# MLA rotary step moved between ScalarE and VectorE, page-row register loads hoisted on the sync queue, and the park wait placed before the first query loop

A Trainium2 kernel in raw Bass, reviewed for correctness before it was run.

## The reference

~~~python
import jax, jax.numpy as jnp
from jax import lax
import numpy as np
D_MODEL = 2048
BATCH = 1
SEQ = 512
DEPTH = 1
DEC_BATCH = 8
DEC_SEQ = 4
PAST_LEN = 2048
PAGE_SIZE = 128
EPS = 1e-6
D_RNN = D_MODEL // 2
LRU_BLOCKS = 16
LRU_BLOCK_W = D_RNN // LRU_BLOCKS
CONV_W = 4
LRU_C = 8.0
MLA_HEADS = 16
Q_LORA = D_MODEL // 4
KV_LORA = D_MODEL // 8
NOPE_DIM = 128
ROPE_DIM = 64
V_DIM = 128
ROPE_THETA = 10000.0
Q_BLOCK = 128
MEM_TOKENS = 256
MEM_HEADS = 4
MEM_HEAD_DIM = D_MODEL // 8
N_BRANCH = 3
PEER_HEADS = 8
PEER_KEYS = 128
PEER_EXPERTS = PEER_KEYS * PEER_KEYS
PEER_KEY_DIM = 128
PEER_TOPK = 16
PEER_BLOCK = 128
kernel_name = "hybrid_rglru_mla_mem_peer_step"
def rmsnorm(x, g):
    xf = x.astype(jnp.float32)
    y = xf * lax.rsqrt(jnp.mean(xf * xf, axis=-1, keepdims=True) + EPS)
    return (y * g.astype(jnp.float32)).astype(x.dtype)
def rope(x, pos):
    half = ROPE_DIM // 2
    inv = ROPE_THETA ** (-jnp.arange(half, dtype=jnp.float32) / half)
    ang = pos.astype(jnp.float32)[:, None] * inv[None, :]
    ang = ang.reshape((ang.shape[0],) + (1,) * (x.ndim - 3) + (half,))
    cos, sin = jnp.cos(ang).astype(x.dtype), jnp.sin(ang).astype(x.dtype)
    x1, x2 = x[..., :half], x[..., half:]
    return jnp.concatenate([x1 * cos - x2 * sin, x1 * sin + x2 * cos], axis=-1)
def causal_conv(xr, conv0, conv_w, conv_b):
    s = xr.shape[1]
    xcat = jnp.concatenate([conv0.astype(xr.dtype), xr], axis=1)
    out = conv_b + sum(xcat[:, k:k + s] * conv_w[k] for k in range(CONV_W))
    return out, xcat[:, s:]
def rglru(xc, h0, w_rec_a, b_rec_a, w_rec_x, b_rec_x, lru_lambda):
    b, s, _ = xc.shape
    xf = xc.astype(jnp.float32)
    xb = xf.reshape(b, s, LRU_BLOCKS, LRU_BLOCK_W)
    r = jax.nn.sigmoid(jnp.einsum('bsni,nij->bsnj', xb, w_rec_a.astype(jnp.float32)).reshape(b, s, D_RNN) + b_rec_a.astype(jnp.float32))
    i = jax.nn.sigmoid(jnp.einsum('bsni,nij->bsnj', xb, w_rec_x.astype(jnp.float32)).reshape(b, s, D_RNN) + b_rec_x.astype(jnp.float32))
    log_a = -LRU_C * r * jax.nn.softplus(-lru_lambda.astype(jnp.float32))
    a = jnp.exp(log_a)
    u = jnp.sqrt(-jnp.expm1(2.0 * log_a)) * (i * xf)
    def step(h, au):
        a_t, u_t = au
        h = a_t * h + u_t
        return h, h
    h_last, hs = lax.scan(step, h0.astype(jnp.float32), (jnp.swapaxes(a, 0, 1), jnp.swapaxes(u, 0, 1)))
    return jnp.swapaxes(hs, 0, 1).astype(xc.dtype), h_last.astype(xc.dtype)
def mla_attend(q_abs, q_pe, ckv, kpe, q_pos, k_pos):
    scale = (NOPE_DIM + ROPE_DIM) ** -0.5
    def one_block(blk):
        qa, qp, pos = blk
        s = (jnp.einsum('bqhc,bkc->bhqk', qa, ckv).astype(jnp.float32)
             + jnp.einsum('bqhr,bkr->bhqk', qp, kpe).astype(jnp.float32)) * scale
        s = jnp.where(k_pos[None, :] <= pos[:, None], s, -jnp.inf)
        p = jax.nn.softmax(s, axis=-1).astype(ckv.dtype)
        return jnp.einsum('bhqk,bkc->bqhc', p, ckv)
    b, sq = q_abs.shape[:2]
    if sq > Q_BLOCK and sq % Q_BLOCK == 0:
        nb = sq // Q_BLOCK
        def split(t):
            return jnp.moveaxis(t.reshape((b, nb, Q_BLOCK) + t.shape[2:]), 1, 0)
        o = lax.map(one_block, (split(q_abs), split(q_pe), q_pos.reshape(nb, Q_BLOCK)))
        return jnp.moveaxis(o, 0, 1).reshape(q_abs.shape)
    return one_block((q_abs, q_pe, q_pos))
def mem_attend(q, k, v):
    s = jnp.einsum('bshd,bmhd->bhsm', q, k).astype(jnp.float32) * (MEM_HEAD_DIM ** -0.5)
    p = jax.nn.softmax(s, axis=-1).astype(v.dtype)
    return jnp.einsum('bhsm,bmhd->bshd', p, v)
def peer(h, w_peer_query, peer_sub_keys, peer_u, peer_v):
    shp = h.shape
    h2 = h.reshape(-1, D_MODEL)
    t = h2.shape[0]
    nb = -(-t // PEER_BLOCK)
    hp = jnp.pad(h2, ((0, nb * PEER_BLOCK - t), (0, 0))).reshape(nb, PEER_BLOCK, D_MODEL)
    def one_block(hb):
        tb = hb.shape[0]
        q = jnp.einsum('td,dhpk->thpk', hb, w_peer_query)
        s = jnp.einsum('thpk,hpnk->thpn', q, peer_sub_keys).astype(jnp.float32)
        s1, i1 = lax.top_k(s[:, :, 0], PEER_TOPK)
        s2, i2 = lax.top_k(s[:, :, 1], PEER_TOPK)
        cand = (s1[..., :, None] + s2[..., None, :]).reshape(tb, PEER_HEADS, PEER_TOPK * PEER_TOPK)
        cidx = (i1[..., :, None] * PEER_KEYS + i2[..., None, :]).reshape(tb, PEER_HEADS, PEER_TOPK * PEER_TOPK)
        top, sel = lax.top_k(cand, PEER_TOPK)
        idx = jnp.take_along_axis(cidx, sel, axis=-1)
        w = jax.nn.softmax(top, axis=-1)
        act = jax.nn.gelu(jnp.einsum('thkd,td->thk', peer_u[idx], hb).astype(jnp.float32))
        return jnp.einsum('thk,thkd->td', (w * act).astype(hb.dtype), peer_v[idx])
    out = lax.map(one_block, hp)
    return out.reshape(-1, D_MODEL)[:t].reshape(shp)
def hybrid_layer(x, mem_k, mem_v, h0, conv0, ckv_past, krope_past,
                 g_mix, w_in, conv_w, conv_b, w_rec_a, b_rec_a, w_rec_x, b_rec_x, lru_lambda, w_o_lru,
                 g_q_a, w_q_b, g_kv_a, w_kv_b, w_o_mla, w_o_mem, w_out,
                 g_ffn, w_peer_query, peer_sub_keys, peer_u, peer_v, g_final):
    b, s, _ = x.shape
    p_len = ckv_past.shape[1]
    h = rmsnorm(x, g_mix)
    proj = h @ w_in
    offsets = np.cumsum([D_RNN, D_RNN, Q_LORA, KV_LORA + ROPE_DIM, MEM_HEADS * MEM_HEAD_DIM]).tolist()
    xr, gr, qa, kva, qm, gates = jnp.split(proj, offsets, axis=-1)
    xc, conv_last = causal_conv(xr, conv0, conv_w, conv_b)
    y_lru, h_last = rglru(xc, h0, w_rec_a, b_rec_a, w_rec_x, b_rec_x, lru_lambda)
    y_lru = y_lru * jax.nn.gelu(gr)
    q_pos = p_len + jnp.arange(s)
    q = jnp.einsum('bsc,chd->bshd', rmsnorm(qa, g_q_a), w_q_b)
    q_nope, q_pe = q[..., :NOPE_DIM], rope(q[..., NOPE_DIM:], q_pos)
    ckv_new = rmsnorm(kva[..., :KV_LORA], g_kv_a)
    krope_new = rope(kva[..., KV_LORA:], q_pos)
    ckv_all = jnp.concatenate([ckv_past.astype(x.dtype), ckv_new], axis=1)
    krope_all = jnp.concatenate([krope_past.astype(x.dtype), krope_new], axis=1)
    k_pos = jnp.arange(p_len + s)
    q_abs = jnp.einsum('bshn,chn->bshc', q_nope, w_kv_b[..., :NOPE_DIM])
    o_lat = mla_attend(q_abs, q_pe, ckv_all, krope_all, q_pos, k_pos)
    o_mla = jnp.einsum('bshc,chv->bshv', o_lat, w_kv_b[..., NOPE_DIM:]).reshape(b, s, MLA_HEADS * V_DIM)
    o_mem = mem_attend(qm.reshape(b, s, MEM_HEADS, MEM_HEAD_DIM), mem_k, mem_v).reshape(b, s, MEM_HEADS * MEM_HEAD_DIM)
    g_l, g_a, g_m = jnp.split(jax.nn.sigmoid(gates), N_BRANCH, axis=-1)
    merged = g_l * (y_lru @ w_o_lru) + g_a * (o_mla @ w_o_mla) + g_m * (o_mem @ w_o_mem)
    x = x + merged @ w_out
    x = x + peer(rmsnorm(x, g_ffn), w_peer_query, peer_sub_keys, peer_u, peer_v)
    return rmsnorm(x, g_final), ckv_new, krope_new, h_last, conv_last
def setup_inputs(seed: int = 0) -> dict:
    key = jax.random.key(seed)
    ks = jax.random.split(key, 40)
    f32 = jnp.float32
    def nrm(k, shape, scale):
        return jax.random.normal(k, shape, f32) * scale
    def gain(k, d):
        return 1.0 + 0.01 * jax.random.normal(k, (d,), f32)
    n_pages = PAST_LEN // PAGE_SIZE
    n_used = DEC_BATCH * n_pages
    n_pool = n_used + (n_used + 3) // 4
    page_table = jax.random.permutation(ks[0], n_pool)[:n_used].reshape(DEC_BATCH, n_pages).astype(jnp.int32)
    in_width = 2 * D_RNN + Q_LORA + KV_LORA + ROPE_DIM + MEM_HEADS * MEM_HEAD_DIM + N_BRANCH * D_MODEL
    a_c = jax.random.uniform(ks[1], (D_RNN,), f32, minval=0.9, maxval=0.999)
    p_a = a_c ** (1.0 / LRU_C)
    lru_lambda = jnp.log(p_a) - jnp.log1p(-p_a)
    return {
        'x_prompt': nrm(ks[2], (BATCH, SEQ, D_MODEL), 1.0),
        'x_sample': nrm(ks[3], (DEC_BATCH, DEC_SEQ, D_MODEL), 1.0),
        'cache_mla_ckv': nrm(ks[4], (n_pool, PAGE_SIZE, KV_LORA), 1.0),
        'cache_mla_krope': nrm(ks[5], (n_pool, PAGE_SIZE, ROPE_DIM), 1.0),
        'cache_mem_k': nrm(ks[6], (DEC_BATCH, MEM_TOKENS, MEM_HEADS, MEM_HEAD_DIM), 1.0),
        'cache_mem_v': nrm(ks[7], (DEC_BATCH, MEM_TOKENS, MEM_HEADS, MEM_HEAD_DIM), 1.0),
        'state_lru_h': nrm(ks[8], (DEC_BATCH, D_RNN), 0.5),
        'state_lru_conv': nrm(ks[9], (DEC_BATCH, CONV_W - 1, D_RNN), 1.0),
        'page_table': page_table,
        'mem_prompt': nrm(ks[10], (BATCH, MEM_TOKENS, D_MODEL), 1.0),
        'g_mix': gain(ks[11], D_MODEL),
        'w_in': nrm(ks[12], (D_MODEL, in_width), D_MODEL ** -0.5),
        'conv_w': nrm(ks[13], (CONV_W, D_RNN), CONV_W ** -0.5),
        'conv_b': nrm(ks[14], (D_RNN,), 0.01),
        'w_rec_a': nrm(ks[15], (LRU_BLOCKS, LRU_BLOCK_W, LRU_BLOCK_W), LRU_BLOCK_W ** -0.5),
        'b_rec_a': nrm(ks[16], (D_RNN,), 0.01),
        'w_rec_x': nrm(ks[17], (LRU_BLOCKS, LRU_BLOCK_W, LRU_BLOCK_W), LRU_BLOCK_W ** -0.5),
        'b_rec_x': nrm(ks[18], (D_RNN,), 0.01),
        'lru_lambda': lru_lambda,
        'w_o_lru': nrm(ks[19], (D_RNN, D_MODEL), D_RNN ** -0.5),
        'g_q_a': gain(ks[20], Q_LORA),
        'w_q_b': nrm(ks[21], (Q_LORA, MLA_HEADS, NOPE_DIM + ROPE_DIM), Q_LORA ** -0.5),
        'g_kv_a': gain(ks[22], KV_LORA),
        'w_kv_b': nrm(ks[23], (KV_LORA, MLA_HEADS, NOPE_DIM + V_DIM), KV_LORA ** -0.5),
        'w_o_mla': nrm(ks[24], (MLA_HEADS * V_DIM, D_MODEL), (MLA_HEADS * V_DIM) ** -0.5),
        'g_mem': gain(ks[25], D_MODEL),
        'w_mem_k': nrm(ks[26], (D_MODEL, MEM_HEADS, MEM_HEAD_DIM), D_MODEL ** -0.5),
        'w_mem_v': nrm(ks[27], (D_MODEL, MEM_HEADS, MEM_HEAD_DIM), D_MODEL ** -0.5),
        'w_o_mem': nrm(ks[28], (MEM_HEADS * MEM_HEAD_DIM, D_MODEL), (MEM_HEADS * MEM_HEAD_DIM) ** -0.5),
        'w_out': nrm(ks[29], (D_MODEL, D_MODEL), D_MODEL ** -0.5),
        'g_ffn': gain(ks[30], D_MODEL),
        'w_peer_query': nrm(ks[31], (D_MODEL, PEER_HEADS, 2, PEER_KEY_DIM), D_MODEL ** -0.5),
        'peer_sub_keys': nrm(ks[32], (PEER_HEADS, 2, PEER_KEYS, PEER_KEY_DIM), PEER_KEY_DIM ** -0.5),
        'peer_u': nrm(ks[33], (PEER_EXPERTS, D_MODEL), D_MODEL ** -0.5),
        'peer_v': nrm(ks[34], (PEER_EXPERTS, D_MODEL), PEER_HEADS ** -0.5),
        'g_final': gain(ks[35], D_MODEL),
    }
def reference(x_prompt, x_sample, cache_mla_ckv, cache_mla_krope, cache_mem_k, cache_mem_v,
              state_lru_h, state_lru_conv, page_table, mem_prompt,
              g_mix, w_in, conv_w, conv_b, w_rec_a, b_rec_a, w_rec_x, b_rec_x, lru_lambda, w_o_lru,
              g_q_a, w_q_b, g_kv_a, w_kv_b, w_o_mla, g_mem, w_mem_k, w_mem_v, w_o_mem, w_out,
              g_ffn, w_peer_query, peer_sub_keys, peer_u, peer_v, g_final):
    weights = (g_mix, w_in, conv_w, conv_b, w_rec_a, b_rec_a, w_rec_x, b_rec_x, lru_lambda, w_o_lru,
               g_q_a, w_q_b, g_kv_a, w_kv_b, w_o_mla, w_o_mem, w_out,
               g_ffn, w_peer_query, peer_sub_keys, peer_u, peer_v, g_final)
    dt = x_prompt.dtype
    b = x_prompt.shape[0]
    mn = rmsnorm(mem_prompt, g_mem)
    mem_k_prompt = jnp.einsum('bmd,dhk->bmhk', mn, w_mem_k)
    mem_v_prompt = jnp.einsum('bmd,dhk->bmhk', mn, w_mem_v)
    y_prompt, ckv_prompt, krope_prompt, lru_h_prompt, lru_conv_prompt = hybrid_layer(
        x_prompt, mem_k_prompt, mem_v_prompt,
        jnp.zeros((b, D_RNN), dt), jnp.zeros((b, CONV_W - 1, D_RNN), dt),
        jnp.zeros((b, 0, KV_LORA), dt), jnp.zeros((b, 0, ROPE_DIM), dt), *weights)
    db = x_sample.shape[0]
    ckv_past = cache_mla_ckv[page_table].reshape(db, -1, KV_LORA)
    krope_past = cache_mla_krope[page_table].reshape(db, -1, ROPE_DIM)
    y_sample, ckv_sample, krope_sample, lru_h_sample, lru_conv_sample = hybrid_layer(
        x_sample, cache_mem_k, cache_mem_v, state_lru_h, state_lru_conv, ckv_past, krope_past, *weights)
    return (y_prompt, y_sample, ckv_prompt, krope_prompt, mem_k_prompt, mem_v_prompt,
            lru_h_prompt, lru_conv_prompt, ckv_sample, krope_sample, lru_h_sample, lru_conv_sample)
_drawn_inputs = setup_inputs
def setup_inputs(seed=0):
    import zlib
    import numpy as np
    out = dict(_drawn_inputs(seed))
    spreads = {}
    factors = {'g_mix': 4.391,
     'b_rec_a': 41.909,
     'b_rec_x': 30.55,
     'g_q_a': 8.0,
     'g_kv_a': 6.3,
     'g_mem': 15.282,
     'g_ffn': 12.156,
     'g_final': 33.813,
     'conv_b': 4.848}
    for name, (base, spread) in spreads.items():
        noise = np.random.default_rng([zlib.crc32(name.encode()), seed]).standard_normal(out[name].shape)
        drawn = base * np.exp(spread * noise) if base else spread * noise
        out[name] = __import__('jax').numpy.asarray(drawn.astype(out[name].dtype))
    for name, factor in factors.items():
        out[name] = (out[name] * factor).astype(out[name].dtype)
    return out
~~~

## The kernel before

This version passed the check below.

Parts that the change does not touch are left out, as marked.

~~~python
from contextlib import ExitStack
import numpy as np
import concourse.bass as bass
from concourse import mybir
F32 = mybir.dt.float32
U32 = mybir.dt.uint32
I32 = mybir.dt.int32
ALU = mybir.AluOpType
ACT = mybir.ActivationFunctionType
AX = mybir.AxisListType
ds = bass.ds
P = 128
D = 2048
SETUP = 16 * 12
KD = D // P
SEQ = 512
NB = 8
NS = 4
SAMP = NB * NS
T = SEQ + SAMP
HALF = T // 2
NRNN = 8
MLA_H = 16
ROPE = 64
PAGES = 16
PAST = PAGES * P
PAIRED = NB // 2
KSLOTS, VSLOTS = 5, 8
MEM = 256
MEM_H = 4
PH = 8
TOPK = 16
EPS = 1e-6
MLA_SCALE = (128 + 64) ** -0.5
MEM_SCALE = 256 ** -0.5
GELU_A = 0.044715
GELU_S = 0.7978845608028654
SLOT = 2048
NROWS = 4
DENSE = 2
EXPERTS = 128 * 128
TILES = {3: 128, 4: 32, 2: 128, 0: 128, 1: 128}
A_TILES, B_TILES = (3, 4), (0, 1, 2)
A_LO, A_N, B_N = 3 * P, P + SAMP, 3 * P
PAIRS = (3, 4, 2, 0, 1)
JOBS = (("u", 3), ("u", 4), ("v", 3), ("v", 4), ("u", 2), ("v", 2), ("v", 0), ("v", 1))
FINAL = (3, 4, 2, 0, 1)
HELD = 88
AHEAD = 48
CHUNK = 32
NBUF = 5
SIX = 126
WRING = 3
RING = 5
TILE = 2048
GR, QM, QA, CKV, KROPE, XR, NPROJ = 0, 8, 16, 20, 22, 23, 31
HT = 0
PROJ = HT + KD * T
OMLA = PROJ + (NPROJ + 1) * T
RINGAT = OMLA + KD * T
SCR = RINGAT + RING * SLOT
NSCR = 7032
ARENA = SCR + NSCR
MN = OMLA
MEMK = MN + KD * MEM
MEMV = MEMK + 8 * MEM
PROJ_ORDER = [XR + c for c in range(8)] + [GR + c for c in range(8)] + [QA, QA + 1, QA + 2, QA + 3, CKV, CKV + 1, KROPE] + [QM + c for c in range(8)]
def proj_pair(n):
    return n % 3 if n < 16 else (n + 1) % 2
class Count:
    def __init__(self, sem):
        self.sem, self.base, self.k, self.i, self.per = sem, 0, 0, None, 0
    def value(self):
        n = self.base + self.k
        return n if self.i is None else self.i * self.per + n
    def up(self, eng, ins):
        self.k += 1
        ins.then_inc(self.sem, 1)
        eng.wait_ge(self.sem, self.value())
    def enter(self, i, per):
        self.base += self.k
# ... lines 82 to 104 left out
CACHE_ORDER = ["cache_k0"] + [f"cache_{x}" for b in range(NB - 1) for x in (f"k{b + 1}", f"v{b}")] + [f"cache_v{NB - 1}"]
# ... lines 106 to 120 left out
PLAN = plan_stream()
U_TILES = 128
STAGES = (("mla_v", 2), ("merge_a", 80), ("out_a", 16), ("query_a", 16), ("merge_b", 80), ("out_b", 16), ("query_b", 16), ("dense", U_TILES))
FIRST, WEIGHTS = {}, 0
# ... lines 125 to 133 left out
def build(nc, A, O):
    with ExitStack() as ctx:
        def sb(name, shape, dt=F32):
            return ctx.enter_context(nc.sbuf_tensor(name, shape, dt))
        def sem(name):
            return ctx.enter_context(nc.semaphore(name))
# ... lines 140 to 144 left out
        psum = ctx.enter_context(nc.psum_tensor("psum", [P, 8, 512], F32))
# ... lines 146 to 152 left out
        NVEC = pos
# ... lines 154 to 160 left out
        def region(off, *shape):
# ... lines 162 to 167 left out
            return r
        def halves(ap):
            return ap.rearrange("p (a b) -> p a b", a=2)
        hT = region(HT, KD, T)
# ... lines 172 to 177 left out
        VALUES = RINGAT + KSLOTS * 1536
# ... lines 179 to 182 left out
        SOFT = VALUES + VSLOTS * 1024
# ... lines 184 to 191 left out
        W = SEQ + NB * 5
        T1, T2, T3, RA, RU = (region(S0 + 2048 + 576 + n * W, W) for n in range(5))
        LOUT = S0 + 2048 + 576 + 5 * W
# ... lines 195 to 218 left out
        qpe = region(X0 + 4 * T + 2048, NB, 64)[0:ROPE]
        ropt = region(S0 + 1024 + 2048 + 2048, T)
        assert S0 + 1024 + 2048 + 2048 + T <= SCR + NSCR and X0 + 4 * T + 2048 + 512 <= OMLA
        spT = region(X0, 17, P)
# ... lines 223 to 249 left out
        TK = SCR + 2304 + 2 * D
# ... lines 251 to 266 left out
        BK = PROJ + 3 * D
# ... lines 268 to 280 left out
        BX = 3 * D
# ... lines 282 to 291 left out
        IDX = {3: idx_3, 4: idx_4, 0: idx_b[:, 0, :], 1: idx_b[:, 1, :], 2: idx_b[:, 2, :]}
        WT = {3: w_a[:, 0, :], 4: w_a[:, 1, :], 0: w_b[:, 0, :], 1: w_b[:, 1, :], 2: w_b[:, 2, :]}
        FIN = {3: lone, 4: x1_s, 0: x1_b[:, 0, :], 1: x1_b[:, 1, :], 2: x1_b[:, 2, :]}
        products = nc.dram_tensor("products", (DENSE * P * EXPERTS, 1), F32, kind="Internal").ap()
        product_cols = products.rearrange("(t p e) o -> p t (e o)", t=DENSE, p=P)
        x1_park = nc.dram_tensor("x1_park", (A_N, D), F32, kind="Internal").ap()
        hf4_park = nc.dram_tensor("hf4_park", (SAMP, D), F32, kind="Internal").ap()
# ... lines 299 to 304 left out
        def gate(M, j):
            if M < 16:
                return region(SCR + (3 * (M % 2) + j) * A_N, A_N)
            at_ = 12 if j == 2 else 6 * (M % 2) + 3 * j
            return hT[:, at_:at_ + 3, A_LO:SEQ]
        def merge_bank(M, k):
            return psum[:, 2 + 3 * (M % 2) + k, 0:A_N if M < 16 else B_N]
        def gate_bank(M, j):
            return psum[:, (3 * M + j) % 2, 0:A_N if M < 16 else B_N]
        def pair(n):
            return psum[:, 2 * n:2 * n + 2, 0:HALF]
        S = {}
# ... lines 317 to 324 left out
        def _(sp_):
            eng = sp_
            for k in range(4):
                eng.dma_start(hT[:, 4 * k:4 * k + 4, :], A["x_cols"][:, 4 * k:4 * k + 4, :]).then_inc(s(f"x_landed{k}"), 16)
            def tile(name, j, i, src, n=TILE):
                g = PLAN[name]
                if i is None:
                    eng.wait_ge(ring_used, RING + g["free"][j])
                else:
                    eng.wait_ge(ring_used, i * g["per"] + (RING + g["base"] + j + 1 - g["per"] + g["slack"]))
                eng.dma_start(slots[g["slots"][j]][:, 0:n], src).then_inc(ring_landed[g["slots"][j]], 16)
            for n in range(NPROJ):
                tile(f"proj{n}", 0, None, A["w_proj"][PROJ_ORDER[n]])
            for j in range(8):
                tile(f"mem_k{j}", 0, None, A["w_mem_k"][j])
            for j in range(8):
                tile(f"mem_v{j}", 0, None, A["w_mem_v"][j])
            for name in CACHE_ORDER:
                tile(name, 0, None, A["mem_kT" if name[6] == "k" else "mem_v"][int(name[7:])])
            with eng.Fori(0, 4) as i:
                for j in range(4):
                    src = A["w_mla_a" if j % 2 == 0 else "w_mla_b"][ds(i * 2 + j // 2, 1)].squeeze(0)
                    tile("mla", j, i, src, TILE if j % 2 == 0 else 1024)
            eng.wait_ge(s("pages_ready"), 1)
            eng.wait_ge(ring_used, PLAN["end"]["base"] + RING)
            for n in range(4 * PAIRED):
                c = 2 * n + 1
                if c >= KSLOTS:
                    eng.wait_ge(s("keys_used"), (c - KSLOTS) // 2 + 1)
                at_ = (2 * (n // 4) + 1) * PAGES + 4 * (n % 4)
                for j in range(4):
                    row = eng.value_load(page_rows[0:1, at_ + j:at_ + j + 1], min_val=0, max_val=(N_POOL - 1) * P)
                    eng.dma_start(key_slots[c % KSLOTS][:, j, :], A["pool_keys"][ds(row, P)]).then_inc(ring_landed[3 + n % 2], 16)
            eng.wait_ge(s("keys_used"), 4 * PAIRED)
            def weights(stage, i, src):
                n = FIRST[stage] + i
                if n >= WRING:
                    eng.wait_ge(s("w_used"), n - WRING + 1)
                eng.dma_start(w_slots[n % WRING], src).then_inc(ring_landed[n % WRING], 16)
            for i in range(2):
                weights("mla_v", i, A["w_mla_v"][i])
            for i in range(80):
                weights("merge_a", i, A["w_merge"][i])
            for i in range(16):
                weights("out_a", i, A["w_out"][i])
            for i in range(16):
                weights("query_a", i, A["w_query"][i])
            for i in range(80):
                weights("merge_b", i, A["w_merge"][i])
            for i in range(16):
                weights("out_b", i, A["w_out"][i])
            for i in range(16):
                weights("query_b", i, A["w_query"][i])
            for n in range(U_TILES):
                weights("dense", n, A["u_cols"][n])
            for turn, t in enumerate(FINAL):
                eng.wait_ge(s("y_done"), turn + 1)
                n = TILES[t]
                eng.dma_start(O["y_tok"][t * P:t * P + n, :], FIN[t][0:n]).then_inc(s("y_stored"), 16)
            eng.wait_ge(s("y_stored"), 80)
        first_row, c = {}, 0
        for job in JOBS:
# ... lines 387 to 389 left out
        V_ROWS = len(v_rows)
# ... lines 391 to 404 left out
        def _(pool):
# ... lines 406 to 411 left out
            def even_keys(n):
# ... lines 413 to 416 left out
                for j in range(4):
                    pg = 2 * (n // 4) * PAGES + 4 * (n % 4) + j
                    pool.indirect_dma_start(key_slots[c % KSLOTS][:, j, :], None, A["pool_keys"],
                                            bass.IndirectOffsetOnAxis(ap=page_rows[:, pg:pg + 1], axis=0))\
                        .then_inc(s(f"keys_in{n % 3}"), 16)
            def pair_values(pair_):
                for c in range(8 * pair_, 8 * pair_ + 8):
# ... lines 424 to 426 left out
                    G = 4 * (2 * pair_ + e) + g
# ... lines 428 to 439 left out
            for table, t in JOBS:
# ... lines 441 to 451 left out
                for r in range(n):
                    c = first_row[table, t] + r
                    row, landed, _n = place(c)
                    if table == "u" and t != 4 and r % 32 == 0:
                        pool.wait_ge(s("idx_ready"), idx_count(t, r))
# ... lines 457 to 463 left out
                    pool.sem_inc(s("turn"), 1)
                    pool.indirect_dma_start(row, None, A[table],
                                            bass.IndirectOffsetOnAxis(ap=idx[:, r:r + 1], axis=0))\
                        .then_inc(landed, 16)
# ... lines 468 to 489 left out
        def _(pe):
# ... lines 491 to 525 left out
            def lru_gates(c):
# ... lines 527 to 529 left out
                cols(pair(2), bd[:, c, :], proj[:, XR + c, :], True, True)
                cols(pair(3), bd[:, 8 + c, :], proj[:, XR + c, :], True, True).then_inc(s("gates_ready"), 1)
            for n in range(16):
                project(n)
# ... lines 534 to 554 left out
            pe.wait_ge(s("gate_tanh"), 16)
            cols(pair(3), swap, proj[:, KROPE, :], True, True).then_inc(s("krope_swapped"), 1)
            pe.wait_ge(s("mem_normed"), KD)
            pe.wait_ge(s("proj_stored"), 30 + RING)
# ... lines 559 to 644 left out
            def query(n, m):
                wa = use("mla", 2 * (n % 2), n // 2)
                for k in range(4):
                    last = cols(pair((0, 1, 3)[m]), wa[:, (4 * m + k) * P:(4 * m + k + 1) * P], proj[:, QA + k, :],
                                k == 0, k == 3)
                last.then_inc(s("q_ready"), 1)
            pe.wait_ge(s("mla_out"), 1)
            query(0, 0)
# ... lines 653 to 655 left out
            for n in range(8):
# ... lines 657 to 677 left out
                if n >= 1:
                    pe.wait_ge(s("q_turned"), n * 3)
                for e in range(2):
                    for c in range(2):
# ... lines 682 to 699 left out
                pe.wait_ge(s("kv_stored"), n * 2 + 1)
                pe.wait_ge(s("q_turned"), n * 3 + 2)
                for u in range(8):
                    e, t = u // 4, u % 4
# ... lines 704 to 942 left out
        def _(act):
# ... lines 944 to 948 left out
            act.dma_start(newmask[:, 0:PAIRED * SAMP], A["newmask"]).then_inc(s("setup_landed"), 16)
            act.dma_start(pages[:, :], A["pages"].broadcast_to([P, NB * PAGES])).then_inc(s("setup_landed"), 16)
            act.dma_start(group_pages, A["group_pages"]).then_inc(s("setup_landed"), 16)
            act.dma_start(cos, A["cos"]).then_inc(s("setup_landed"), 16)
            act.dma_start(sin, A["sin"]).then_inc(s("setup_landed"), 16)
            act.dma_start(bd, A["w_rec"]).then_inc(s("setup_landed"), 16)
            act.dma_start(mn, A["mem_cols"]).then_inc(s("setup_landed"), 16)
# ... lines 956 to 979 left out
            def conv_input(c):
# ... lines 981 to 983 left out
                else:
                    act.wait_ge(s("xp_zeroed"), 1)
                a_(xp[:, 3:], proj[:, XR + c, 0:SEQ], ACT.Copy).then_inc(s("xp_copied"), 1)
            act.wait_ge(s("setup_landed"), SETUP)
            act.wait_ge(s("x_summed"), KD)
# ... lines 989 to 994 left out
            def lru(c):
# ... lines 996 to 999 left out
                else:
                    act.wait_ge(s("mem_normed"), KD)
                a_(halves(T1[:, 0:T]), pair(2), ACT.Tanh, bias=v("b_a", c, 1), scale=0.5).then_inc(s("gate_tanh"), 1)
                a_(halves(T2[:, 0:T]), pair(3), ACT.Tanh, bias=v("b_x", c, 1), scale=0.5).then_inc(s("gate_tanh"), 1)
                act.wait_ge(s("lru_z"), c + 1)
                a_(RA[:, 0:SEQ], T1[:, 0:SEQ], ACT.Exp, scale=-1.0).then_inc(s("lru_a"), 1)
# ... lines 1006 to 1027 left out
            for c in range(8):
                act.wait_ge(ring_used, 32 + c + RING)
                a_(memk[:, c, :], psum[:, c % 2, 0:MEM], ACT.Copy).then_inc(s("memk_stored"), 1)
            act.wait_ge(s("lru_done"), NRNN)
            act.wait_ge(s("clast_done"), 2)
# ... lines 1033 to 1038 left out
            for n in range(2):
                act.wait_ge(ring_used, 43 + 4 * n + RING)
                for m in range(2):
                    a_(memv[:, m, n * 512:(n + 1) * 512], psum[:, 2 * n + m, :], ACT.Copy).then_inc(s("memv_stored"), 1)
            act.wait_ge(s("memv_stored"), 4)
            act.wait_ge(s("memk_stored"), 8)
# ... lines 1045 to 1058 left out
            def keep_probs(u):
                act.wait_ge(s("mem_turned"), u + 1)
                if u % 4 == 0 and u >= 4:
                    act.wait_ge(s("mem_pv"), 2 * (u // 4))
                a_(mpT[:, :, (u % 4) * P:(u % 4 + 1) * P], psum[:, 2, 0:256].rearrange("p (m n) -> p m n", m=2), ACT.Copy).then_inc(s("mem_pT"), 1)
            mem_exp(0)
            mem_exp(1)
            cache_exp(0)
            for b in range(NB):
                keep_probs(2 * b)
                keep_probs(2 * b + 1)
                if b < NB - 1:
                    mem_exp(2 * b + 2)
                act.wait_ge(s("smem_turned"), b + 1)
                if b >= 1:
                    act.wait_ge(ring_used, cache_used(f"cache_v{b - 1}"))
                a_(sp_T, psum[:, 7, 0:256].rearrange("p (m n) -> p m n", m=2), ACT.Copy).then_inc(s("smem_pT"), 1)
                if b < NB - 1:
                    mem_exp(2 * b + 3)
                    cache_exp(b + 1)
            act.wait_ge(s("stored"), 96)
            act.wait_ge(s("smem_out"), 2)
            with act.Fori(0, 4) as i:
                for e2 in range(2):
                    n = i * 2 + e2
                    for m in range(2):
                        act.wait_ge(s("q_ready"), n * 3 + m + 1)
                        a_(halves(qn[:, m, :]), pair(m), ACT.Copy).then_inc(s("q_stored"), 1)
                    act.wait_ge(s("kv_ready"), n * 2 + 1)
                    a_(kn, psum[:, 0:2, :], ACT.Copy).then_inc(s("kv_stored"), 1)
                    act.wait_ge(s("q_ready"), n * 3 + 3)
                    for b in range(4):
                        a_(halves(ropt)[32 * b:32 * b + 32], pair(3)[32 * (b ^ 1):32 * (b ^ 1) + 32], ACT.Copy)
                    a_(halves(qraw), pair(3), ACT.Copy).then_inc(s("q_stored"), 1)
                    act.wait_ge(s("kv_ready"), n * 2 + 2)
                    a_(vv.rearrange("p (a b) n -> p a (b n)", a=2), psum[:, 2:4, :], ACT.Copy).then_inc(s("kv_stored"), 1)
                    for u in range(8 + 3):
                        if u < 8:
                            t = u % 4
                            act.wait_ge(s("mla_max"), n * 8 + u + 1)
                            if u >= 4:
                                act.wait_ge(s("mla_turned"), n * 8 + u - 3)
                            exp(pbuf[:, u % 4, 0:(t + 1) * P], psum[:, u % 4, 0:(t + 1) * P], v("nm", u % 4, 1), MLA_SCALE,
                                v("sum", u % 4, 1), s("mla_exp"))
                        if u >= 3:
                            q = u - 3
                            t = q % 4
                            act.wait_ge(s("mla_turned"), n * 8 + q + 1)
                            if q == 4:
                                act.wait_ge(s("mla_pv"), n * 2 + 1)
                            a_(pT[:, 0:t + 1, t * P:(t + 1) * P],
                               psum[:, 5 + q % 2, 0:(t + 1) * P].rearrange("p (j n) -> p j n", n=P), ACT.Copy).then_inc(s("mla_pT"), 1)
            act.wait_ge(s("ckvn_turned"), 1)
            a_(ckvn, psum[0:SAMP, 5, 0:256], ACT.Copy).then_inc(s("ckvn_stored"), 1)
            for p in range(PAIRED):
                act.wait_ge(s("smla_max"), p + 1)
                for g in range(6):
                    if g < 4:
                        exp(sp[:, 512 * g:512 * (g + 1)].rearrange("p (j a t) -> p a j t", j=4, a=4),
                            psum[:, g, :].rearrange("p (a j t) -> p a j t", a=4, j=4), v("nm", 0, 1), MLA_SCALE, v("sum", g, 1), s("smla_exp"))
# ... lines 1119 to 1122 left out
                    if 1 <= g < 5:
                        a_(spT[:, 4 * g - 4:4 * g, :], psum[:, 5 + (g - 1) % 2, :].rearrange("p (j n) -> p j n", j=4), ACT.Copy).then_inc(s("smla_pT"), 1)
                    elif g == 5:
                        a_(spT[0:SAMP, 16, :], psum[0:SAMP, 5, 0:P], ACT.Copy).then_inc(s("smla_pT"), 1)
            act.wait_ge(s("omla_done"), 1)
            act.dma_start(x1_3, A["x_tok"][A_LO:SEQ, :]).then_inc(s("x_tok_landed"), 16)
# ... lines 1129 to 1132 left out
            def gates(M):
                for j, after in enumerate((1, 2, 4)):
                    act.wait_ge(s("w_used"), merge_tile(M) + after)
                    if j == 0 and M >= 2:
# ... lines 1137 to 1142 left out
            def norm_root(name, t, turn):
                act.wait_ge(s(name + "_inv"), turn + 1)
                r = v("s", t, 1)[0:TILES[t]]
                a_(r, r, ACT.Sqrt).then_inc(s(name + "_rms"), 1)
            for M in range(16):
                gates(M)
            act.wait_ge(s("w_used"), FIRST["out_a"])
            act.dma_start(keysT_a, A["keysT"]).then_inc(s("keys_landed"), 16)
            def keep_turned(u, bank, n, out):
                act.wait_ge(s("x1_turned"), u + 1)
                r = out.shape[2]
                for j in range(4):
                    ins = a_(out[:, 4 * n + j, :], psum[:, bank, j * P:j * P + r], ACT.Copy, scale=v("g_ffn_col", 4 * n + j, 1))
                ins.then_inc(s("hfT_stored"), 1)
            for u in range(8):
                lo, r = (u % 2) * P, (P, SAMP)[u % 2]
                keep_turned(u, u % 4, u // 2, hfT_a[:, :, lo:lo + r])
            act.wait_ge(s("x1_stored"), 7)
            square("ffn", 3, lone, x1_3)
            act.wait_ge(s("x1_stored"), 8)
            square("ffn", 4, hf_4[0:SAMP], x1_4[0:SAMP])
            norm_root("ffn", 3, 0)
            norm_root("ffn", 4, 1)
            act.dma_start(x1_park[0:P], x1_3).then_inc(s("parked"), 16)
            act.dma_start(x1_park[P:A_N], x1_4[0:SAMP]).then_inc(s("parked"), 16)
            act.wait_ge(s("hf_done"), 2)
            act.dma_start(hf4_park, hf_4[0:SAMP]).then_inc(s("parked"), 16)
            for u in range(17):
                if u < 16:
                    act.wait_ge(s("w_used"), FIRST["query_a"] + u + 1)
                    if u >= 2:
                        act.wait_ge(s("scored"), u - 1)
                    a_(qT_a[u % 2], psum[:, 5 + u % 2, 0:A_N], ACT.Copy).then_inc(s("qT_stored"), 1)
                if u >= 1:
                    act.wait_ge(s("scored"), u)
                    if u == 1:
                        act.wait_ge(s("parked"), 48)
                    a_(scores_s[0:SAMP, u - 1, :], psum[0:SAMP, (3, 4)[(u - 1) % 2], 0:P], ACT.Copy).then_inc(s("scores_kept"), 1)
            def gelu_tanh(turn, x):
                act.wait_ge(s("gelu_in"), turn + 1)
                a_(x, x, ACT.Tanh, scale=GELU_S).then_inc(s("gelu_tanh"), 1)
            for M in range(16, 32):
                gates(M)
                if M == 24:
                    act.wait_ge(s("top_shifted"), 1)
                    a_(w_a, w_a, ACT.Exp).then_inc(s("top_exp"), 1)
                if M == 26:
                    gelu_tanh(0, atmp_3)
                if M == 29:
                    gelu_tanh(1, atmp_s)
            act.wait_ge(s("w_used"), FIRST["out_b"])
            act.wait_ge(s("merge_step"), 160)
            for t in B_TILES:
                act.dma_start(x1_b[:, t, :], A["x_tok"][t * P:(t + 1) * P, :]).then_inc(s("x_tok_landed"), 16)
            act.dma_start(gain_b, A["g_ffn"].broadcast_to([P, D])).then_inc(s("gain_landed"), 16)
            act.dma_start(keysT_b, A["keysT"]).then_inc(s("keys_landed"), 16)
            for u in range(12):
                n, t = u // 3, u % 3
                keep_turned(8 + u, 6 + u % 2, n, hfT_b[:, :, t * P:(t + 1) * P])
            for turn, t in enumerate((2, 0, 1)):
                square("ffn", t, hf_b[:, t, :], x1_b[:, t, :])
            for turn, t in enumerate((2, 0, 1)):
                norm_root("ffn", t, 2 + turn)
            act.dma_start(x1_s[0:SAMP], x1_park[P:A_N]).then_inc(s("x_tok_landed"), 16)
            for u in range(17):
                if u < 16:
                    act.wait_ge(s("w_used"), FIRST["query_b"] + u + 1)
                    if u >= 2:
                        act.wait_ge(s("scored"), 16 + u - 1)
                    a_(qT_b[:, u % 2, :], psum[:, u % 2, 0:B_N], ACT.Copy).then_inc(s("qT_stored"), 1)
                if u >= 1:
                    act.wait_ge(s("scored"), 16 + u)
                    for t in range(2):
                        a_(kept_scores(t, u - 1), psum[:, 4 + (u - 1) % 2, t * P:(t + 1) * P], ACT.Copy).then_inc(s("scores_kept"), 1)
            for b in range(32):
                g = b % 2
# ... lines 1219 to 1221 left out
                for t in range(DENSE):
                    a_(product_buf[:, g, t, :], psum[:, 4 + DENSE * g + t, :], ACT.Copy, scale=v("s", t, 1)).then_inc(s("products_copied"), 1)
                act.wait_ge(s("products_copied"), DENSE * (b + 1))
                act.dma_start(product_cols[:, :, 512 * b:512 * b + 512], product_buf[:, g]).then_inc(s(f"products_stored{g}"), 16)
# ... lines 1226 to 1247 left out
        def _(dve):
            V = nc.vector
            own = Count(s("dve_step"))
            def do(ins):
                own.up(dve, ins)
            V.memset(ones[:, :], 1.0).then_inc(s("ones_set"), 1)
            dve.sem_inc(ring_used, RING)
# ... lines 1255 to 1267 left out
            dve.wait_ge(s("x_summed"), KD)
            V.tensor_scalar(halves(x_scale), pair(3), 1.0 / D, EPS, ALU.mult, ALU.add).then_inc(s("x_inv"), 1)
            dve.wait_ge(s("x_inv"), 1)
            V.reciprocal(x_scale, x_scale).then_inc(s("x_inv"), 1)
# ... lines 1272 to 1274 left out
            do(V.tensor_copy(pages[:, :].bitcast(F32), pages[:, :]))
            V.tensor_scalar(page_rows, pages[:, :].bitcast(F32), 128.0, v("lane"), ALU.mult, ALU.add).then_inc(s("pages_ready"), 1)
            do(V.memset(xp[:, 0:3], 0.0))
            dve.wait_ge(s("x_rms"), 1)
            dve.sem_inc(s("xp_zeroed"), 1)
            def keep_proj(n):
                dve.wait_ge(ring_used, n + 1 + RING)
                V.tensor_tensor(halves(proj[:, PROJ_ORDER[n], :]), pair(proj_pair(n)), halves(x_scale), ALU.mult).then_inc(s("proj_stored"), 1)
            dve.wait_ge(s("lam_exp"), 1)
            do(V.tensor_scalar(v("s"), v("e"), 2.0, None, ALU.add))
# ... lines 1285 to 1297 left out
            def conv(c):
# ... lines 1299 to 1310 left out
                for k in range(1, 4):
                    ins = V.scalar_tensor_tensor(x[:, 0:SEQ], xp[:, k:k + SEQ], v("conv_w", 8 * k + c, 1), x[:, 0:SEQ], ALU.mult, ALU.add)
                    if k < 3:
                        do(ins)
                    else:
                        ins.then_inc(s("conv_done"), 1)
            RAs = RA[:, SEQ:].rearrange("p (b q) -> p b q", b=NB)
            RUs = RU[:, SEQ:].rearrange("p (b q) -> p b q", b=NB)
# ... lines 1319 to 1358 left out
            dve.wait_ge(s("proj_stored"), 23 + RING)
            norm("qa", pair(2), halves(qa_scale), 4, 512, lambda k: halves(proj[:, QA + k, :]), "g_q")
            norm("kv", pair(3), halves(kv_scale), 2, 256, lambda k: halves(proj[:, CKV + k, :]), "g_kv")
            keep_proj(28)
            lru(6)
# ... lines 1364 to 1367 left out
            dve.wait_ge(s("qa_normed"), 4)
            V.tensor_tensor(halves(part_sq[0]), pair(3), halves(sin), ALU.mult).then_inc(s("krope_done"), 1)
            dve.wait_ge(s("krope_done"), 1)
            do(V.tensor_tensor(proj[:, KROPE, :], proj[:, KROPE, :], cos, ALU.mult))
# ... lines 1372 to 1398 left out
            mem_norm(0)
            mem_norm(1)
            cache_max(0)
            for b in range(NB):
                if b < NB - 1:
                    mem_max(2 * b + 2)
                cache_norm(b)
                if b < NB - 1:
                    mem_max(2 * b + 3)
                    mem_norm(2 * b + 2)
                    mem_norm(2 * b + 3)
                    cache_max(b + 1)
                if b % 2 == 1:
                    dve.wait_ge(s("mem_pv"), b + 1)
                    for c in range(2):
                        V.tensor_copy(proj[:, QM + b - 1 + c, 0:SEQ], psum[:, 4 + c, :]).then_inc(s("mem_out"), 1)
            dve.wait_ge(ring_used, cache_used(f"cache_v{NB - 1}"))
            V.tensor_copy(sp_p, psum[:, 6, 0:256]).then_inc(s("smem_probs"), 1)
            dve.wait_ge(s("smem_turned"), NB + 1)
            for c in range(2):
                V.tensor_copy(proj[:, QM:QM + 8, SEQ:T].rearrange("p (h c) t -> p c h t", c=2)[:, c],
                              psum[:, 7, c * P:(c + 1) * P].rearrange("p (h t) -> p h t", h=MEM_H)).then_inc(s("smem_out"), 1)
            PER = 2 * (1 + 16)
            with dve.Fori(0, 4) as i:
                own.enter(i, 2 * (8 + 8 + 8) + 2 * 1)
                for e2 in range(2):
                    n = i * 2 + e2
                    dve.wait_ge(s("q_stored"), n * 3 + 3)
                    V.tensor_tensor(ropt, ropt, sin, ALU.mult).then_inc(s("q_turned"), 1)
                    dve.wait_ge(s("q_turned"), n * 3 + 1)
                    do(V.tensor_tensor(qp, qraw, cos, ALU.mult))
                    V.tensor_tensor(qp, qp, ropt, ALU.add).then_inc(s("q_turned"), 1)
                    for u in range(9):
                        if u == 1:
                            dve.wait_ge(s("q_turned"), n * 3 + 2)
                            dve.wait_ge(ring_used, i * 4 + (PLAN["mla"]["base"] + 2 * e2 + 2 + RING))
                            for e in range(2):
                                for c in range(2):
                                    V.tensor_copy(qabs[:, c, :, ds(i * 16 + e2 * 8 + e * 4, 4)],
                                                  psum[:, 4, (2 * e + c) * SAMP:(2 * e + c + 1) * SAMP].rearrange("p (b q) -> p b q", b=NB))\
                                        .then_inc(s("qabs_stored"), 1)
                                V.tensor_copy(qpe[:, :, ds(i * 16 + e2 * 8 + e * 4, 4)],
                                              qp[64 * e:64 * e + 64, SEQ:T].rearrange("p (b q) -> p b q", b=NB)).then_inc(s("qabs_stored"), 1)
                            dve.wait_ge(s("qabs_stored"), n * 6 + 6)
                            dve.sem_inc(s("q_turned"), 1)
                        if u < 8:
                            e, t = u // 4, u % 4
                            dve.wait_ge(s("mla_scores"), n * 8 + u + 1)
                            bank = psum[:, u % 4, :]
                            do(V.tensor_tensor(bank[:, t * P:(t + 1) * P], bank[:, t * P:(t + 1) * P], causal, ALU.add))
                            neg_max(bank[:, 0:(t + 1) * P], v("nm", u % 4, 1), MLA_SCALE, s("mla_max"))
                        if u >= 1:
                            q = u - 1
                            dve.wait_ge(s("mla_exp"), n * 8 + q + 1)
                            normalise(pbuf[:, q % 4, 0:(q % 4 + 1) * P], v("rc", q % 4, 1), v("sum", q % 4, 1), s("mla_probs"))
                    for e in range(2):
# ... lines 1455 to 1457 left out
            def keep_out(p):
                dve.wait_ge(s("smla_out_turned"), p + 1)
                o = os_.rearrange("p c (h b q) -> p c h b q", h=MLA_H, b=NB)
                for c in range(2):
                    ins = V.tensor_copy(o[:, c, :, 2 * p:2 * p + 2, :],
                                        psum[:, 7, 256 + P * c:256 + P * c + P].rearrange("p (e h q) -> p h e q", e=2, h=MLA_H))
                    if c == 0:
                        do(ins)
                    else:
                        ins.then_inc(s("smla_stored"), 1)
            for p in range(PAIRED):
                nm = [v("nm", g, 1) for g in range(4)]
# ... lines 1470 to 1515 left out
            for n in range(4):
# ... lines 1517 to 1520 left out
                for k in range(4):
                    ins = V.scalar_tensor_tensor(x, psum[32 * k:32 * k + 32, 5 + 2 * (n % 2), :], 0.5, x, ALU.mult, ALU.add)
                    if k < 3:
                        do(ins)
                    else:
                        ins.then_inc(s("x1_stored"), 1)
            def norm_scale(name, t, turn):
                r = v("s", t, 1)[0:TILES[t]]
# ... lines 1529 to 1587 left out
            def shift_tops(w, tsum, tiles):
# ... lines 1589 to 1591 left out
                for j, t in enumerate(tiles):
# ... lines 1593 to 1596 left out
                    else:
                        ins.then_inc(s("top_shifted"), 1)
            def share_tops(w, tsum, turn, signal):
                wv = w.rearrange("p t (h k) -> p (t h) k", k=TOPK)
# ... lines 1601 to 1611 left out
            def u_row(c, h, out):
# ... lines 1613 to 1615 left out
                dve.wait_ge(landed, n)
                V.tensor_tensor_reduce(row, row, h, 1.0, 0.0, ALU.mult, ALU.add, out).then_inc(s("rows_used"), 1)
            taken = 0
            def take(n):
                nonlocal taken
                for c in range(taken, taken + n):
# ... lines 1622 to 1628 left out
                    elif c < first_row["v", 3]:
# ... lines 1630 to 1633 left out
                        row = row.rearrange("p (k n) -> p k n", k=KD)
                        V.tensor_tensor_reduce(row, row, lone_s, 1.0, 0.0, ALU.mult, ALU.add, acts_s[:, r:r + 1]).then_inc(s("rows_used"), 1)
                    elif c >= first_row["v", 4]:
                        r = c - first_row["v", 4]
# ... lines 1638 to 1646 left out
                        else:
                            ins = V.scalar_tensor_tensor(acc_s, row, w, acc_s, ALU.mult, ALU.add)
                        ins.then_inc(s("rows_used"), 1)
                        dve.wait_ge(s("rows_used"), c + 1)
                    else:
# ... lines 1652 to 1655 left out
                        dve.wait_ge(landed, k)
                        V.scalar_tensor_tensor(lone, row, atmp_3[:, r:r + 1], lone, ALU.mult, ALU.add).then_inc(s("rows_used"), 1)
                        dve.wait_ge(s("rows_used"), c + 1)
                taken += n
# ... lines 1660 to 1663 left out
            for u in range(16):
# ... lines 1665 to 1668 left out
                if u == 3:
                    dve.wait_ge(s("parked"), 48)
                    pairs_a(3, 0)
                if u >= 9:
# ... lines 1673 to 1762 left out
            for job, t in enumerate((2, 0, 1)):
                a = acc[job % 2]
                for r in range(P):
                    c = first_row["v", t] + r
                    row, landed, n = place(c)
                    dve.wait_ge(landed, n)
                    V.scalar_tensor_tensor(a, four(row), atmp_b[:, t, r:r + 1], a if r else four(x1_b[:, t, :]), ALU.mult, ALU.add).then_inc(s("rows_used"), 1)
                    dve.wait_ge(s("rows_used"), c + 1)
                    ahead = P * (job - 1) + r
# ... lines 1772 to 1799 left out
def layouts(np, inp):
# ... lines 1801 to 1810 left out
    A = {"x_cols": feat(x_tok)}
# ... lines 1812 to 1870 left out
    where = np.concatenate([np.arange(SEQ), PAST + np.tile(np.arange(NS), NB)]).astype(np.float32)
# ... lines 1872 to 1876 left out
    A["steps"] = np.tile(np.arange(TOPK, dtype=np.float32), (P, 1))
    return A
N_POOL = 160
OUTS = {"y_tok": (T, D), "ckv": (P, 2, T), "krope": (ROPE, T), "memk": (P, 8, MEM), "memv": (P, 2, 1024),
        "h_last": (P, 8, NB + 1), "conv_last": (P, 8, (NB + 1) * 3)}
def kernel(**inputs):
# ... lines 1883 to 1886 left out
    A = {k: nc.dram_tensor("in_" + k, a.shape, mybir.dt.from_np(a.dtype), kind="ExternalInput").ap() for k, a in arrays.items()}
    O = {k: nc.dram_tensor("out_" + k, shape, F32, kind="ExternalOutput").ap() for k, shape in OUTS.items()}
# ... lines 1889 to 1901 left out
~~~

## The change

The change shortens the ScalarE path of the prompt MLA loop. The half-swapped query needed for rotary embedding is no longer copied out of PSUM by four ScalarE instructions. VectorE instead reads the swapped 32-partition blocks of `pair(3)` directly and multiplies them by `sin` into `ropt`, while ScalarE copies `qraw`. On the sync queue the four page rows of a key chunk are loaded into registers before the slot wait, so the DMAs issue as soon as a slot is free. The ScalarE wait for the parked rows now stands once before the `query_a` loop.

~~~diff
--- before.py
+++ after.py
@@ -348,13 +348,13 @@
             eng.wait_ge(s("pages_ready"), 1)
             eng.wait_ge(ring_used, PLAN["end"]["base"] + RING)
             for n in range(4 * PAIRED):
                 c = 2 * n + 1
+                at_ = (2 * (n // 4) + 1) * PAGES + 4 * (n % 4)
+                firsts = [eng.value_load(page_rows[0:1, at_ + j:at_ + j + 1], min_val=0, max_val=(N_POOL - 1) * P) for j in range(4)]
                 if c >= KSLOTS:
                     eng.wait_ge(s("keys_used"), (c - KSLOTS) // 2 + 1)
-                at_ = (2 * (n // 4) + 1) * PAGES + 4 * (n % 4)
-                for j in range(4):
-                    row = eng.value_load(page_rows[0:1, at_ + j:at_ + j + 1], min_val=0, max_val=(N_POOL - 1) * P)
+                for j, row in enumerate(firsts):
                     eng.dma_start(key_slots[c % KSLOTS][:, j, :], A["pool_keys"][ds(row, P)]).then_inc(ring_landed[3 + n % 2], 16)
             eng.wait_ge(s("keys_used"), 4 * PAIRED)
             def weights(stage, i, src):
                 n = FIRST[stage] + i
@@ -1086,10 +1086,8 @@
                         a_(halves(qn[:, m, :]), pair(m), ACT.Copy).then_inc(s("q_stored"), 1)
                     act.wait_ge(s("kv_ready"), n * 2 + 1)
                     a_(kn, psum[:, 0:2, :], ACT.Copy).then_inc(s("kv_stored"), 1)
                     act.wait_ge(s("q_ready"), n * 3 + 3)
-                    for b in range(4):
-                        a_(halves(ropt)[32 * b:32 * b + 32], pair(3)[32 * (b ^ 1):32 * (b ^ 1) + 32], ACT.Copy)
                     a_(halves(qraw), pair(3), ACT.Copy).then_inc(s("q_stored"), 1)
                     act.wait_ge(s("kv_ready"), n * 2 + 2)
                     a_(vv.rearrange("p (a b) n -> p a (b n)", a=2), psum[:, 2:4, :], ACT.Copy).then_inc(s("kv_stored"), 1)
                     for u in range(8 + 3):
@@ -1166,18 +1164,17 @@
             act.dma_start(x1_park[0:P], x1_3).then_inc(s("parked"), 16)
             act.dma_start(x1_park[P:A_N], x1_4[0:SAMP]).then_inc(s("parked"), 16)
             act.wait_ge(s("hf_done"), 2)
             act.dma_start(hf4_park, hf_4[0:SAMP]).then_inc(s("parked"), 16)
+            act.wait_ge(s("parked"), 48)
             for u in range(17):
                 if u < 16:
                     act.wait_ge(s("w_used"), FIRST["query_a"] + u + 1)
                     if u >= 2:
                         act.wait_ge(s("scored"), u - 1)
                     a_(qT_a[u % 2], psum[:, 5 + u % 2, 0:A_N], ACT.Copy).then_inc(s("qT_stored"), 1)
                 if u >= 1:
                     act.wait_ge(s("scored"), u)
-                    if u == 1:
-                        act.wait_ge(s("parked"), 48)
                     a_(scores_s[0:SAMP, u - 1, :], psum[0:SAMP, (3, 4)[(u - 1) % 2], 0:P], ACT.Copy).then_inc(s("scores_kept"), 1)
             def gelu_tanh(turn, x):
                 act.wait_ge(s("gelu_in"), turn + 1)
                 a_(x, x, ACT.Tanh, scale=GELU_S).then_inc(s("gelu_tanh"), 1)
@@ -1422,10 +1419,14 @@
             with dve.Fori(0, 4) as i:
                 own.enter(i, 2 * (8 + 8 + 8) + 2 * 1)
                 for e2 in range(2):
                     n = i * 2 + e2
+                    dve.wait_ge(s("q_ready"), n * 3 + 3)
+                    for b in range(4):
+                        ins = V.tensor_tensor(halves(ropt)[32 * b:32 * b + 32], pair(3)[32 * (b ^ 1):32 * (b ^ 1) + 32],
+                                              halves(sin)[32 * b:32 * b + 32], ALU.mult)
+                    ins.then_inc(s("q_turned"), 1)
                     dve.wait_ge(s("q_stored"), n * 3 + 3)
-                    V.tensor_tensor(ropt, ropt, sin, ALU.mult).then_inc(s("q_turned"), 1)
                     dve.wait_ge(s("q_turned"), n * 3 + 1)
                     do(V.tensor_tensor(qp, qraw, cos, ALU.mult))
                     V.tensor_tensor(qp, qp, ropt, ALU.add).then_inc(s("q_turned"), 1)
                     for u in range(9):
~~~

## The check

The check is the build for the chip, then a run in the instruction-level simulator with its race detector on. The run must end, and the outputs must be finite and agree with the reference within bounds. The ways it can end:

A. it passes
B. a data race: two accesses to the same memory (SBUF, PSUM or DRAM) that nothing orders, a PSUM bank conflict among them
C. a semaphore race: a wait that different increments can meet, or an increment or clear that is not ordered with a wait and can change what the wait sees
D. deadlock or hang: instructions wait on each other for ever, whether the build finds the cycle, the simulator stops, or the run times out
E. NaN or inf turns up in an output or on the way
F. wrong values: finite, but they differ from the reference by more than the check allows
G. a read of memory that was never written or still holds another tile's data, or an access out of bounds
H. the build refuses the kernel: no space, an operand or instruction that the hardware rules do not allow, or a check of the builder such as low-precision accumulation
I. the chip stops the program with an error

## The review, before the run

**Rotary step, PSUM side (highest risk).** `pair(3)` is `psum[:, 6:8, 0:272]`, banks 6 and 7 on all partitions.
- PE writes it in `query(n, 2)`, which raises `q_ready` to 3n+3.
- ScalarE waits for 3n+3 and runs `a_(halves(qraw), pair(3), ACT.Copy)` over all four quadrants.
- VectorE now waits for the same `q_ready` value and runs four `V.tensor_tensor` reads of `pair(3)[32 * (b ^ 1):...]`, which together cover the same quadrants.
- `dve.wait_ge(s("q_stored"), n * 3 + 3)` stands after those four reads, and ScalarE waits for nothing from VectorE before its copy. Two engines can therefore access banks 6 and 7 at once, on every one of the eight trips.

The Trainium skill's page "PSUM — Partial Sum Buffer" says that ScalarE and VectorE on one bank and quadrant collide even when both only read. Before the change ScalarE alone read this pair, and VectorE worked from `ropt` and `qraw` in SBUF. The visible code elsewhere keeps the two engines on separate banks or orders them, as `mla_max` does before `exp`.

**Rotary step, `ropt` at n = 0.** `ropt` is `region(S0 + 5120, T)`, covering S0+5120 to S0+5664.
- With W = 552, `RU` covers S0+4832 to S0+5384 and `LOUT` starts at S0+5384, so `ropt` overlaps both.
- `LOUT` looks like the staging for `h_last` (72 columns), which a DMA reads and counts in `stored`.
- Only ScalarE visibly waits: `act.wait_ge(s("stored"), 96)` before its loop. The old VectorE multiply inherited that order through `q_stored`.
- The new first write needs only `q_ready` ≥ 3 from PE. No visible PE or VectorE wait carries `stored`, though an omitted line might.

This is a second candidate for an unordered pair.

**PE overwriting banks 6 and 7.** Safe as far as shown. PE waits `q_turned` ≥ 3n+2 before the scores, after VectorE's reads. Turned probabilities use banks 5 and 6 later, and K, V and `qabs` use banks 0 to 4.

**Counts.** `q_turned` still rises three times per n: the last of the four multiplies, the add, and the `sem_inc`. `q_stored` still rises three times, since the removed copies carried no increment. `own.enter` is unaffected because the new multiplies do not use `do`.

**Same-engine order.** One increment on the last of four VectorE instructions covers the earlier three, as `keep_turned` does on ScalarE. `dve.wait_ge(s("q_turned"), n * 3 + 1)` precedes the read of `ropt`. The rewrite on the next trip follows the wait for 3n+2.

**Operands and values.** Shapes are [32, 2, 272] throughout. The result is still swapped block times `sin` of the destination block, so values do not change. Only one input is in SBUF; the other is in PSUM. The different start quadrants therefore do not meet the two-SBUF-input restriction. The existing `x1` accumulation already mixes `psum[32 * k:...]` with an SBUF input in this way.

**Deadlock.** `q_ready` precedes `q_stored` on the same chain, so VectorE's added wait closes no cycle.

**Sync queue.** `pages_ready` is awaited before all loads. Four row values are live instead of one, and their order matches j. Slot waits and `ring_landed` counts are unchanged. The remaining doubt is whether each `value_load` keeps its own register.

**Park wait.** The three DMAs add 48 and the last needs `hf_done` 2, which ScalarE already waits for before it copies any query result. Waiting earlier only strengthens the order before `qT_a` and `scores_s`.

**Least trust:** the four VectorE reads of `pair(3)` placed before the `q_stored` wait, together with the first write of `ropt`.

Chances: A 21%, B 66%, C 2%, D 2%, E 1%, F 3%, G 1%, H 3%, I 1%.

Forecast: B

## The result

The version failed with a data race.

~~~text
PsumBankConflict: PSUM bank conflict (core 0): Activation READ(psum) and the earlier DVE READ(psum) both use PSUM bank 6, partitions 0-31, and nothing orders them: the earlier instruction is DVE instruction #459 and engine Activation is only synchronized with DVE instructions through #457. Two engines may not access one 2048-byte PSUM bank within the same 32-partition quadrant at the same time, reads included and whether or not their bytes overlap (here partitions 0-31 on DVE and 0-127 on Activation): the bank is one single-ported RAM per partition and the hardware does not arbitrate. On trn2 the NEFF runs to completion and NRT reports TRAINIUM_NC_ERROR_TYPE_PSUM_COLLISION (NRT_EXEC_COMPLETED_WITH_ERR, code 1004), a colliding read can return corrupted data and a colliding Activation or DVE write is mostly dropped; measured for every pairing of a PE write, an Activation read or write and a DVE read or write in one block, clean across quadrants and across banks. Order the two with a semaphore wait, or put them on different banks. (neuron-cc's scheduler fences such pairs, in a pass concourse does not run; Tile serializes the accesses to each PSUM bank.)
Prior Instruction I-17984 : DVE TensorTensor out=[dt.float32@arena_set+1718080:[[52088, 32], [1, 544]]] in=[dt.float32@psum_set+3072:[[4096, 32], [512, 2], [1, 272]], dt.float32@arena_set+1712416:[[52088, 32], [1, 544]]] op=AluOpType.mult 
Current Instruction I-16058 : ACT Activation wait:S[q_ready]>=R[Activation_tmp_16055] out=[dt.float32@arena_set+22304:[[52088, 128], [1, 544]]] in=[dt.float32@psum_set+3072:[[4096, 128], [512, 2], [1, 272]], 0, 1, 0] func=ActivationFunctionType.Copy  update:S[q_stored]++1
~~~

## The repair

A later version passed the same check. Against the failing version:

~~~diff
--- before.py
+++ after.py
@@ -1414,24 +1414,23 @@
             dve.wait_ge(s("smem_turned"), NB + 1)
             for c in range(2):
                 V.tensor_copy(proj[:, QM:QM + 8, SEQ:T].rearrange("p (h c) t -> p c h t", c=2)[:, c],
                               psum[:, 7, c * P:(c + 1) * P].rearrange("p (h t) -> p h t", h=MEM_H)).then_inc(s("smem_out"), 1)
             PER = 2 * (1 + 16)
             with dve.Fori(0, 4) as i:
                 own.enter(i, 2 * (8 + 8 + 8) + 2 * 1)
                 for e2 in range(2):
                     n = i * 2 + e2
-                    dve.wait_ge(s("q_ready"), n * 3 + 3)
+                    dve.wait_ge(s("q_stored"), n * 3 + 3)
                     for b in range(4):
                         ins = V.tensor_tensor(halves(ropt)[32 * b:32 * b + 32], pair(3)[32 * (b ^ 1):32 * (b ^ 1) + 32],
                                               halves(sin)[32 * b:32 * b + 32], ALU.mult)
                     ins.then_inc(s("q_turned"), 1)
-                    dve.wait_ge(s("q_stored"), n * 3 + 3)
                     dve.wait_ge(s("q_turned"), n * 3 + 1)
                     do(V.tensor_tensor(qp, qraw, cos, ALU.mult))
                     V.tensor_tensor(qp, qp, ropt, ALU.add).then_inc(s("q_turned"), 1)
                     for u in range(9):
                         if u == 1:
                             dve.wait_ge(s("q_turned"), n * 3 + 2)
                             dve.wait_ge(ring_used, i * 4 + (PLAN["mla"]["base"] + 2 * e2 + 2 + RING))
                             for e in range(2):
                                 for c in range(2):
~~~

## Which parts matter

Each of these was run through the same check:

- only the part of the repair at lines 1423 to 1423 (from `dve.wait_ge(s("q_ready"), n * 3 + 3)`) of the failing version: passed the check
- only the part of the repair at lines 1428 to 1428 (from `dve.wait_ge(s("q_stored"), n * 3 + 3)`) of the failing version: failed with a data race, as before

## Why

`pair(3)` is `psum[:, 6:8, 0:272]`, that is banks 6 and 7 on all 128 partitions. In the version before, only ScalarE read it between PE's `query(n, 2)` and its reuse. The four swap copies and the `qraw` copy all ran on that one engine, and VectorE worked from `ropt` and `qraw` in SBUF.

The change removes the four copies and lets VectorE read the pair directly:

- `dve.wait_ge(s("q_ready"), n * 3 + 3)`
- four `V.tensor_tensor(...)` with `pair(3)[32 * (b ^ 1):32 * (b ^ 1) + 32]` as an input

ScalarE still does `act.wait_ge(s("q_ready"), n * 3 + 3)` and then `a_(halves(qraw), pair(3), ACT.Copy)`. Both engines are released by the same PE increment. That orders each of them after PE and says nothing about one against the other. VectorE's `dve.wait_ge(s("q_stored"), n * 3 + 3)`, which does wait for the `qraw` copy, stands after the four reads. Before its copy ScalarE waits for nothing that those reads raise.

The message fits line by line:

- Both instructions read `psum_set+3072`. 3072 = 6 × 512, so this is bank 6.
- The VectorE access covers 32 partitions from partition 0, so it is the trip with `32 * (b ^ 1) = 0`, which is b = 1. Its output offset confirms this: 1718080 = 32 × 52088 + 51264, so it starts at partition 32 of `ropt`.
- The ScalarE access has 128 partitions, waits on `q_ready` and updates `q_stored`. That is the `qraw` copy.
- VectorE read first, and ScalarE was "only synchronized with DVE instructions through #457", short of #459.

Both accesses are reads, but the rule counts reads on one bank and quadrant.

The repair has two parts, and the separate runs decide between them. Changing the first wait from `q_ready` to `q_stored` passed on its own. Deleting the later `q_stored` wait on its own failed as before. The later wait has the same value as the new first one, so with the first part in place it is redundant, and its deletion is tidying.

The first part is a cure. `q_stored` rises three times per n: twice for `qn[:, m, :]` and once on the `qraw` copy itself. At 3n+3 that copy has completed, so VectorE's reads start after ScalarE has left banks 6 and 7. The copy waited for `q_ready` 3n+3, so PE's writes stay covered too. The four ScalarE copies remain removed. VectorE now starts its multiplies after the `qraw` copy.

The hoisted `value_load` calls on the sync queue and the earlier `parked` wait are unchanged in the passing version, so they have nothing to do with the failure.

One more point. `ropt` covers S0+5120 to S0+5664 and overlaps `LOUT` at S0+5384. In the failing version the first `ropt` write did not visibly depend on ScalarE's `act.wait_ge(s("stored"), 96)`. Waiting for `q_stored` gives that order as well.

## On a chip

It can do harm on a trn2 chip when the two reads overlap in time: the Trainium skill's page "PSUM — Partial Sum Buffer" reports measured ScalarE and VectorE reads of one bank and quadrant that raise `PSUM_COLLISION` (status 1004) and mostly return wrong data. Here that would corrupt `ropt` or `qraw`, and so the rotary part of the queries. How often the reads would overlap in this kernel was not run.

## The review in hindsight

The forecast was right, and the named place is the place in the tool's message. The deciding step set the positions of the waits on the two engines against each other: "`dve.wait_ge(s("q_stored"), n * 3 + 3)` stands after those four reads, and ScalarE waits for nothing from VectorE before its copy." It then counted reads against reads as a conflict, which is what the checker reported, on bank 6, one of the two banks it had worked out for `pair(3)`.

The second candidate, `ropt` over `LOUT` at n = 0, was marked as open because lines are left out. No run confirms it, and the line that passed gives that order too. The sections on counts, the sync queue and the park wait agree with the later passing version, which keeps those edits.

## What to carry to other kernels

When a change makes a second engine read a PSUM bank directly instead of taking an SBUF copy, look for an order between the two readers as well as between the writer and each reader. A shared wait on the producer's semaphore releases both readers and orders nothing between them. On trn2 two engines on one bank and 32-partition quadrant at the same time conflict even if both only read. A wait that would give the order helps only if it stands before the access: the right semaphore one line too late leaves the race as it was.
